# A change to a kernel

A Trainium2 kernel in raw Bass. Each change is traced through the code before it is run; then its result is given, and at the end why.

## The inputs

From the reference program:

~~~python
D_MODEL = 1024
BATCH = 1
SEQ = 512
DEPTH = 2
CHUNK = 64
HEAD_DIM = 64
ROPE_THETA = 10000.0
EPS = 1e-6
NEG = -1e30
SWA_WINDOW = 128
SWA_CHUNKS = SWA_WINDOW // CHUNK
SWA_Q_HEADS = 8
SWA_KV_HEADS = 2
SWA_GROUP = SWA_Q_HEADS // SWA_KV_HEADS
SWA_WIDTH = SWA_Q_HEADS * HEAD_DIM
SWA_KV_WIDTH = SWA_KV_HEADS * HEAD_DIM
SSM_WIDTH = 256
SSM_GROUP_CH = 16
SSM_GROUPS = SSM_WIDTH // SSM_GROUP_CH
SSM_STATE = 64
SSM_DT_MIN = 1e-3
SSM_DT_MAX = 1e-1
FOX_HEADS = 4
FOX_WIDTH = FOX_HEADS * HEAD_DIM
FOX_BLOCK = 128
MIX_WIDTH = SWA_WIDTH + SSM_WIDTH + FOX_WIDTH
D_FF = 2816
IN_SIZES = (SWA_WIDTH, SWA_KV_WIDTH, SWA_KV_WIDTH, SSM_WIDTH, FOX_WIDTH, FOX_WIDTH, FOX_WIDTH, FOX_HEADS)
IN_WIDTH = sum(IN_SIZES)
IN_SPLITS = tuple(int(s) for s in np.cumsum(IN_SIZES)[:-1])
MIX_SPLITS = (SWA_WIDTH, SWA_WIDTH + SSM_WIDTH)
kernel_name = "hymba_swa_s5_fox_macaron_trunk"
~~~

The reference program's inputs, by name, type and shape:

~~~text
x: float32 [1, 512, 1024]
norm_gains: float32 [2, 6, 1024]
ffn1_gate: float32 [2, 1024, 2816]
ffn1_up: float32 [2, 1024, 2816]
ffn1_down: float32 [2, 2816, 1024]
w_in: float32 [2, 1024, 1796]
swa_sinks: float32 [2, 8]
ssm_lambda_re: float32 [2, 16, 64]
ssm_lambda_im: float32 [2, 16, 64]
ssm_log_dt: float32 [2, 16]
ssm_b_re: float32 [2, 16, 64, 16]
ssm_b_im: float32 [2, 16, 64, 16]
ssm_c_re: float32 [2, 16, 16, 64]
ssm_c_im: float32 [2, 16, 16, 64]
ssm_d: float32 [2, 256]
ssm_glu_w: float32 [2, 256, 256]
ssm_glu_b: float32 [2, 256]
fox_f_bias: float32 [2, 4]
mix_norm_gain: float32 [2, 1024]
w_out: float32 [2, 1024, 1024]
ffn2_gate: float32 [2, 1024, 2816]
ffn2_up: float32 [2, 1024, 2816]
ffn2_down: float32 [2, 2816, 1024]
~~~

## The kernel

This version passes the check below. Parts that the changes do not touch are left out, as marked.

~~~python
from contextlib import ExitStack
import numpy as np
import concourse.bass as bass
from concourse import mybir
F32 = mybir.dt.float32
F32R = mybir.dt.float32r
BF16 = mybir.dt.bfloat16
I32 = mybir.dt.int32
ALU = mybir.AluOpType
ACT = mybir.ActivationFunctionType
AX = mybir.AxisListType
P = 128
SEQ = 512
D_MODEL = 1024
DEPTH = 2
N_MLOAD = 2
D_FF = 2816
KD = D_MODEL // P
KF = D_FF // P
KH = KF // 2
TOK = SEQ // P
HD = 64
SWA_HEADS, FOX_HEADS = 8, 4
SWA_PAIRS, FOX_PAIRS = SWA_HEADS // 2, FOX_HEADS // 2
QA0, KA0, VA0, US0, QC0, KC0, VC0, FC0, IN_W = 0, 512, 640, 768, 1024, 1280, 1536, 1792, 1796
STATES = 64
ST = 16 * STATES // P
EPS = 1e-6
NEG = -1e30
SCALE = HD ** -0.5
LAG_N, LAG_T, LAG_PV = 2, 3, 4
PROBS = 3
CL = 8
NCH = SEQ // CL
GROUPS = 16
# ... lines 36 to 45 stand in the diff
U_GU1 = 0
U_DOWN1 = U_GU1 + N_GU
U_IN = U_DOWN1 + N_DOWN
# ... lines 49 to 51 left out
U_LAYER = U_DOWN2 + N_DOWN
# ... lines 53 to 90 left out
def ahead(s, i):
    pi = s % 3
# ... lines 93 to 100 left out
def last_item(pr):
    return (pr + 1) * TOK if pr < SWA_PAIRS else SWA_PAIRS * TOK + (pr - SWA_PAIRS + 1) * 2 * TOK
K_ID, K_CAUSAL, K_SWA, K_COS, K_SIN = 0, 128, 256, 512, 1024
K_ALL = 1536
# ... lines 105 to 111 stand in the diff
    k = np.arange(P)[None, :]
    t[:, K_ID:K_ID + P] = np.eye(P, dtype=np.float32)
    t[:, K_CAUSAL:K_CAUSAL + P] = np.where(k <= q, 0.0, NEG)
    t[:, K_SWA:K_SWA + P] = np.where((q < 64) & (k >= 64), 0.0, NEG)
    t[:, K_SWA + P:K_SWA + 2 * P] = np.where((q < 64) & (k >= 64), NEG, 0.0)
    inv = (np.float32(10000.0) ** (-np.arange(0, HD, 2, dtype=np.float32) / np.float32(HD))).astype(np.float32)
    ang = np.arange(SEQ, dtype=np.float32)[:, None] * inv[None, :]
# ... lines 119 to 123 left out
def build(nc, x, norm_gains, ffn1_gate, ffn1_up, ffn1_down, w_in, swa_sinks, lam_re, lam_im, log_dt,
# ... lines 125 to 131 left out
    with ExitStack() as ctx:
        def sb(name, shape, dt=F32):
            return ctx.enter_context(nc.sbuf_tensor(name, shape, dt))
        def sem(name):
            return ctx.enter_context(nc.semaphore(name))
        hT = sb("hT", [P, KD, SEQ])
        xl = sb("xl", [P, KD, SEQ], F32R)
        with ExitStack() as alias:
            yF = alias.enter_context(nc.sbuf_tensor("yF", [P, KD, SEQ], F32))
        xh = sb("xh", [P, KD, SEQ], F32R)
        raw = sb("raw", [P, RAW_SLOTS, KH, P])
# ... lines 143 to 147 left out
        sig = sb("sig", [P, 2, SEQ])
        full = sb("full", [P, 2, SEQ])
# ... lines 150 to 152 left out
        prm = sb("prm", [P, R_A])
        ident = sb("ident", [P, P])
        identb = sb("identb", [P, P], BF16)
        maskb = sb("maskb", [P, K_COS - K_CAUSAL], BF16)
        ones = sb("ones", [P, P])
        eps_t = sb("eps_t", [P, 1])
        ln_t = sb("ln_t", [P, 1])
        sinks = sb("sinks", [P, DEPTH, SWA_HEADS])
        nsinks = sb("nsinks", [P, DEPTH, SWA_HEADS])
        fbias = sb("fbias", [P, DEPTH])
        ssm = sb("ssm", [P, 18, DEPTH * ST])
        dskT = sb("dskT", [P, GROUPS])
        rotc = sb("rotc", [P, 2, ST, NCH])
        dec = sb("dec", [P, ST, NCH])
        wk = sb("wk", [P, 5, ST])
        stat = sb("stat", [P, PROBS, 8])
# ... lines 169 to 174 stand in the diff
            at("hh_head", [P, H_FREE, SEQ])
            bbd = at("bbd", [P, 2, ST, CL, 16])
            prod = at("prod", [P, 2, ST, CL, 16])
# ... lines 178 to 201 left out
        with ExitStack() as alias:
            cmat = alias.enter_context(nc.sbuf_tensor("cmat", [P, 2, ST, P], F32))
# ... lines 204 to 223 left out
        ps = [ctx.enter_context(nc.psum_tensor(f"ps{b}", [P, SEQ], F32)) for b in range(8)]
        S_BANK, PT_BANK, PV_BANK, Y_BANK = (2, 3), 4, 0, (5, 7)
        SET_BANK = (4, 5)
        BU_BANK, POST_BANK, PRE_BANK = (6, 7), 6, 7
        DOWN = (4, 5)
        GLU_BANK = (5, 7)
        BRANCH = ((6, 0, 3, 4 * P), (5, 4, 5, 2 * P), (7, 6, 7, 2 * P))
# ... lines 231 to 233 left out
        unit_done = sem("unit_multiplied")
# ... lines 235 to 246 left out
        h_new = sem("residual_tile_ready")
# ... lines 248 to 256 left out
        x_hi = sem("input_tile_hi_ready")
        x_rdy = sem("input_tile_split_ready")
        dve_c = sem("vector_step")
        act_c = sem("scalar_step")
        pool_c = sem("pool_step")
# ... lines 262 to 268 stand in the diff
        s_set2 = sem("params_transposed")
        s_xt = sem("input_transposed")
        s_ssm = sem("ssm_scalars_ready")
        s_act0 = sem("ssm_function_done")
# ... lines 273 to 332 left out
        def w_high(slot, k0, k1):
            return wh[:, slot, k0:k1, :] if slot < SPLIT_SLOTS else (whx, whq, whr)[slot - SPLIT_SLOTS][:, k0:k1, :]
        def w_low(slot, k0, k1):
            return wl[:, slot, k0:k1, :] if slot < SPLIT_SLOTS else (wlx, wlq, wlr)[slot - SPLIT_SLOTS][:, k0:k1, :]
        def w_tile(high, slot, k):
# ... lines 338 to 356 stand in the diff
                sp.dma_start(dst, src).then_inc(landed[slot], 16)
# ... lines 358 to 364 stand in the diff
                with sp.Fori(0, KD // 2) as j:
                    for i in range(4):
                        rows = slice((i % 2) * KH * P, (i % 2 + 1) * KH * P)
                        load(l * U_LAYER + j * 4 + base_down + i, i, raw[:, i, :, :],
                             down[bass.ds(l, 1), rows, bass.ds(j * (2 * P) + (i // 2) * P, P)]
                             .rearrange("a (k p) f -> p (a k) f", p=P))
            def mixer_params(l):
                sp.wait_ge(y_used, l * (3 * KD) + KD + 2)
                sp.dma_start(view2(cosr[:, :, :]), const[:, K_COS:K_ALL]).then_inc(m_load, 16)
                sp.dma_start(gluw[:, :, :], glu_w[bass.ds(l, 1)].rearrange("a (k p) n -> p (a k) n", p=P)).then_inc(m_load, 16)
# ... lines 375 to 391 left out
            for t in range(TOK):
                sp.wait_ge(s_rowc, TOK + t + 1)
                sp.dma_start(out[0, t * P:(t + 1) * P, :],
                             yF[:, 2 * t:2 * t + 2, :].rearrange("p a n -> p (a n)")).then_inc(s_out, 16)
            sp.wait_ge(s_out, 16 * TOK)
# ... lines 397 to 415 stand in the diff
                return pe.matmul(bank, w_tile(False, slot, kw), xh[:, kx, :], start=False, stop=last)
            def unit_x(n, slot, bank, k0=0, nk=KD):
                pe.wait_ge(w_split, n + RAW_SLOTS + 1)
                for k in range(nk):
                    mm = three(bank, slot, k, k0 + k, k0 + k == 0, k0 + k == KD - 1)
# ... lines 421 to 429 stand in the diff
                            pe.wait_ge(w_split, cols[u][0] + RAW_SLOTS + 1)
                    for k in ks:
                        pe.wait_ge(x_hi, xn * KD + k + 1)
                        for u in us_:
                            bank = ps[u][:, :]
                            pe.matmul(bank, w_tile(True, cols[u][1], k), xh[:, k, :], start=(k == 0), stop=False)
                            pe.matmul(bank, w_tile(False, cols[u][1], k), xh[:, k, :], start=False, stop=False)
                        pe.wait_ge(x_rdy, xn * KD + k + 1)
                        for u in us_:
                            mm = pe.matmul(ps[u][:, :], w_tile(True, cols[u][1], k), xl[:, k, :], start=False, stop=(k == KD - 1))
                            if k == KD - 1:
                                mm.then_inc(unit_done, cols[u][2])
            def pre_norm(s):
                pe.wait_ge(sq_sum, (s + 1) * (KD - 1))
                pe.matmul(ps[PRE_BANK][:, :], ones[:, :], acc[:, :], start=True, stop=True).then_inc(pre_mm, 1)
# ... lines 445 to 454 left out
            def ssm_matrix(l, step):
                if step >= 2:
                    pe.wait_ge(z_ev, l * STEPS + step - 1)
                bank = ps[SET_BANK[step % 2]]
                if step == 0:
                    pe.wait_ge(z_bc, (l + 1) * (16 * 9))
                    for ri in range(2):
                        for T in range(2):
                            mm = pe.transpose(bank[:, (ri * 2 + T) * P:(ri * 2 + T + 1) * P], cnat[:, ri, T, :], ident[:, :])
                elif step <= 4:
                    pe.wait_ge(z_vd, l * 12 + 6)
                    ri, th = (step - 1) // 2, (step - 1) % 2
                    for t in range(4):
                        mm = pe.transpose(bank[:, t * P:(t + 1) * P],
                                          bbd[:, ri, th * 4 + t, :, :].rearrange("p i c -> p (i c)"), ident[:, :])
                else:
                    pe.wait_ge(z_ev, l * STEPS + step)
                    for t in range(ST):
                        for ri in range(2):
                            for h in range(2):
                                r = slice(64 * h, 64 * h + 64)
                                mm = pe.matmul(ps[SET_BANK[h]][:, t * 16:t * 16 + 16],
                                               bbd[r, ri, t, :, :].rearrange("p i c -> p (i c)"),
                                               cT[r, ri, t, :], start=(ri == 0), stop=(ri == 1), skip_group_check=True)
                                if t == ST - 1 and ri == 1 and h == 0:
                                    mm.then_inc(g_mm, 1)
                mm.then_inc(z_mm, 1)
            def ffn(l, base_gu, base_down, f_ffn, d_base):
                pi = 2 * f_ffn
                tiles = l * (2 * KF) + f_ffn * KF
# ... lines 485 to 490 stand in the diff
                    unit_x(n0 + u, gu_slot(u), ps[2 * gu_pair(u // 2) + u % 2][:, :])
                def four(j, step_of, first=False):
                    for i in range(4):
                        if i % 2 == 0:
                            pe.wait_ge(gu_free, tiles + 3 + i // 2 if first else j * 2 + (tiles + i // 2 + 1))
# ... lines 496 to 498 left out
                def steps(j):
# ... lines 500 to 508 left out
                def down_pair(j, peeled):
                    for i in range(4):
# ... lines 511 to 518 left out
                        for k in range(KH):
# ... lines 520 to 522 left out
                            mm = pe.matmul(bank, wl[:, slot, k, :], Hh[:, f, :], start=False, stop=(f == KF - 1))
# ... lines 524 to 528 left out
            def mixer(l):
# ... lines 530 to 540 left out
                def project_half(m, half):
# ... lines 542 to 546 left out
                    for k in range(half * (KD // 2), (half + 1) * (KD // 2)):
                        mm = three(ps[b][:, :], in_slot(u), k, k, k == 0, k == KD - 1)
                    if half:
                        mm.then_inc(unit_done, 1)
                def values(v):
# ... lines 552 to 554 left out
                    for t in range(TOK):
                        mm = pe.transpose(ps[PT_BANK][:, t * P:(t + 1) * P], vT[:, t * P:(t + 1) * P], ident[:, :])
                    mm.then_inc(vt_mm, 1)
                def ssm_in():
# ... lines 559 to 561 left out
                    for t in range(ST):
                        for h in range(2):
                            for ri in range(2):
                                mm = pe.matmul(ps[BU_BANK[ri]][64 * h:64 * h + 64, t * NCH:(t + 1) * NCH],
# ... lines 566 to 630 left out
                def attend(n):
# ... lines 632 to 640 left out
                    for a in (range(2) if kind == "swa" else [h % 2]):
                        for b, kt in enumerate(keys):
# ... lines 643 to 646 left out
                            mm = pe.matmul(ps[PV_BANK][64 * a:64 * a + 64, i * P:(i + 1) * P], v,
# ... lines 648 to 661 left out
                def glu():
                    pe.wait_ge(y_ld, (l + 1) * 16)
                    for m in range(2):
                        for k in range(2):
                            mm = pe.matmul(ps[GLU_BANK[m]][:, :], gluw[:, k, m * P:(m + 1) * P], us[:, k, :],
                                           start=(k == 0), stop=(k == 1))
                        mm.then_inc(gl_mm, 1)
                def out_part(d0, ks):
                    n = l * U_LAYER + U_OUT + d0
                    for k in ks:
# ... lines 672 to 679 left out
                        for d in (d0, d0 + 1):
                            mm = three(ps[out_bank(d)][:, :], out_slot(d), k, k, k == 0, k == KD - 1)
# ... lines 682 to 734 left out
            for half in range(2):
                pe.wait_ge(h_new, KD + DEPTH * 3 * KD - (4 if half == 0 else 0))
                for t in range(TOK):
                    for k in range(4):
                        mm = pe.transpose(ps[2 * t + half][:, k * P:(k + 1) * P],
                                          hT[:, 4 * half + k, t * P:(t + 1) * P], ident[:, :])
# ... lines 741 to 761 stand in the diff
                act.activation(w_high(slot, k0, nk), raw[:, slot4, 0:nk - k0, :], ACT.Copy).then_inc(w_hi, 1)
            def split_unit(n, slot, nk=KD, occupant=2, k0=0):
                split(n, n // 4, n % 4, slot, nk, occupant, k0)
            def split_ahead(s, i):
                n, slot, k0, k1, since = ahead(s, i)
                split_unit(n, slot, k1, since, k0)
            def root(total, width, r, lns, ln_count, done):
                act.activation(r, total, ACT.Ln, bias=eps_t[:, :], scale=1.0 / width).then_inc(lns, 1)
                act.wait_ge(lns, ln_count)
                act.activation(r, r, ACT.Exp, scale=-0.5).then_inc(done, 1)
            def post_norm(s):
                if s + 1 < 3 * DEPTH:
                    for i in third(s + 1):
                        split_ahead(s + 1, i)
                act.wait_ge(post_sum, s + 1)
                root(ps[POST_BANK][:, :], D_MODEL, rstd[:, :], ln_rdy, s * 2 + 2, post_r)
                if s + 1 < 3 * DEPTH:
# ... lines 779 to 792 stand in the diff
                split_ahead(s, fourth(s) + 2)
            def square_out(dn, last_unit, bank):
                act.wait_ge(unit_done, last_unit + SPLIT_SLOTS + 1)
                act.wait_ge(y_used, dn + 1)
                act.activation(sq[:, bank % 2, :], ps[bank][:, :], ACT.Square).then_inc(sq_rdy, 1)
            def ssm_matrix(l, step):
                act.wait_ge(z_mm, l * STEPS + step + 1)
                bank = ps[SET_BANK[step % 2]]
                if step == 0:
                    for ri in range(2):
                        for h in range(2):
                            r = slice(64 * h, 64 * h + 64)
                            src = bank[r, ri * 2 * P:(ri + 1) * 2 * P].rearrange("p (t g c) -> p t g c", g=2, c=16)
                            last = act.activation(cT[r, ri, :, :], src[:, :, h, :], ACT.Copy, scale=-1.0 if ri else 1.0)
                            last.then_inc(z_ev if ri and h else act_c, 1)
                elif step <= 4:
                    if step == 2:
                        act.wait_ge(z_zero, (l + 1) * 64)
                    if step >= 3:
                        act.wait_ge(z_st[step % 2], l * 32 + 16)
                    act.activation(evict[:, step % 2, :], bank[:, :], ACT.Copy).then_inc(z_ev, 1)
                else:
                    act.wait_ge(g_mm, l + 1)
                    for h in range(2):
                        act.activation(resp[:, :, :].rearrange("p (t h) c -> p t h c", h=2)[:, :, h, :],
                                       ps[SET_BANK[h]][:, 0:P].rearrange("p (t c) -> p t c", c=16),
                                       ACT.Copy).then_inc(z_ev if h else act_c, 1)
            def ffn(l, base_gu, base_down, f_ffn, d_base):
                def sigmoid(fn, between=None):
# ... lines 822 to 825 left out
                    act.activation(e, e, ACT.Exp, scale=-1.0).then_inc(si_a, 1)
                    act.wait_ge(si_a, fn * 4 + 2)
                    act.activation(e, e, ACT.Ln, bias=ones[:, 0:1]).then_inc(si_a, 1)
# ... lines 829 to 831 left out
                    act.activation(e, e, ACT.Exp).then_inc(si_a, 1)
                def high(fn, b, f_slice):
                    act.wait_ge(h_full, fn + 1)
                    act.activation(Hh[:, f_slice, :], full[:, b:b + 1, :], ACT.Copy).then_inc(h_hi, 1)
                tiles = l * (2 * KF) + f_ffn * KF
                n0 = l * U_LAYER + base_gu
                for f in range(4):
                    sigmoid(tiles + f, (lambda: split_unit(n0 + 6 + f, gu_slot(6 + f))) if f else None)
                    if f == 0:
                        act.wait_ge(unit_done, n0 + 3 + SPLIT_SLOTS + 1)
                        high(tiles, 0, bass.ds(0, 1))
                        split_unit(n0 + 6, gu_slot(6))
                    if f:
# ... lines 845 to 850 stand in the diff
                            sigmoid(f + tiles)
                        else:
# ... lines 853 to 860 stand in the diff
                if f_ffn == 0:
                    for j in range(3, SET_J):
                        four(j, steps(j), 0, l + 1 if j == SET_J - 1 else None)
                with act.Fori(3 if f_ffn else SET_J, KF // 2) as j:
                    four(j, {})
                fn = tiles + KF - 1
# ... lines 867 to 883 left out
            def mixer(l):
# ... lines 885 to 947 left out
                def square(d):
                    if d < 4:
                        src = qa[:, d, :]
                        act.wait_ge(o_free, l * N_PAIRS + d + 1)
                    elif d < 6:
                        src = yB[:, d - 4, :]
                        act.wait_ge(gl_v, l * 6 + d + 1)
                    else:
                        src = qf[:, 2 * (d - 6), :]
# ... lines 957 to 966 left out
                def branch_root(b):
                    bank, _, _, width = BRANCH[b]
# ... lines 969 to 976 left out
                for s in range(N_ITEMS + LAG_PV):
# ... lines 978 to 998 left out
                    if s - 1 in GELU_AT:
                        T = GELU_AT.index(s - 1)
# ... lines 1001 to 1019 left out
                n = l * U_LAYER + U_OUT
                for d in range(KD):
                    for i in SPLIT_BEHIND.get(d, ()):
                        split_unit(n + i, out_slot(i), KD, {4: 3, 5: 5}.get(i, 2))
                    if d == 7:
# ... lines 1025 to 1033 stand in the diff
                post_norm(l * 3)
                pre_norm(l * 3 + 1)
                mixer(l)
                post_norm(l * 3 + 1)
# ... lines 1038 to 1040 left out
            for half in range(2):
                for t in range(TOK):
                    act.wait_ge(s_row, half * TOK + t + 1)
                    if half == 0 and t == 0:
                        act.wait_ge(h_new, KD + DEPTH * 3 * KD)
                    act.activation(yF[:, 2 * t + half, :], ps[2 * t + half][:, :], ACT.Copy).then_inc(s_rowc, 1)
        @block.vector
        def _(dve):
            V = nc.vector
            steps = [0]
            def link(ins):
                steps[0] += 1
                ins.then_inc(dve_c, 1)
                dve.wait_ge(dve_c, steps[0])
            dve.sem_inc(w_split, RAW_SLOTS)
            dve.sem_inc(gu_free, 2)
            dve.sem_inc(y_used, 2)
            dve.sem_inc(proj_free[0], 1)
            dve.sem_inc(proj_free[1], 1)
# ... lines 1060 to 1117 stand in the diff
                                w_high(slot, k0, nk).bitcast(F32), ALU.subtract).then_inc(w_split, 1)
            def low_unit(n, slot, nk=KD, k0=0):
                low(n, n % 4, slot, nk, k0)
            def low_ahead(s, i):
                n, slot, k0, k1, _ = ahead(s, i)
                low_unit(n, slot, k1, k0)
            def x_low(s, d):
                l, pi = s // 3, s % 3
                dve.wait_ge(x_hi, (l * 4 + STAGE_X[pi]) * KD + d + 1)
                V.scalar_tensor_tensor(xl[:, d, :], hT[:, d, :], prm[:, bass.ds(l * 48 + STAGE_GAIN[pi] * KD + d, 1)],
                                       xh[:, d, :].bitcast(F32), ALU.mult, ALU.subtract).then_inc(x_rdy, 1)
            def pre_sum(s):
                for d in range(KD):
                    dve.wait_ge(psq, s * KD + d + 1)
                    if d == 1:
                        V.tensor_tensor(acc[:, :], sq[:, 0, :], sq[:, 1, :], ALU.add).then_inc(sq_sum, 1)
                    elif d:
                        dve.wait_ge(sq_sum, s * (KD - 1) + d - 1)
                        V.tensor_tensor(acc[:, :], acc[:, :], sq[:, d % 2, :], ALU.add).then_inc(sq_sum, 1)
# ... lines 1137 to 1167 left out
            def ffn(l, base_gu, base_down, f_ffn, d_base, post_gain):
# ... lines 1169 to 1190 left out
                tiles = l * (2 * KF) + f_ffn * KF
# ... lines 1192 to 1270 left out
            def mixer(l):
# ... lines 1272 to 1424 left out
                for s_ in range(N_ITEMS + LAG_N):
# ... lines 1426 to 1438 left out
                    if s_ in GELU_AT:
                        T = GELU_AT.index(s_)
# ... lines 1441 to 1446 left out
                    if s_ - 2 in GELU_AT:
                        T = GELU_AT.index(s_ - 2)
# ... lines 1449 to 1463 left out
                    if s_ in ADD_AT:
                        d = ADD_AT[s_]
                        dve.wait_ge(b_sq, l * KD + d + 1)
                        if d in (1, 5):
                            if d == 5:
                                dve.wait_ge(b_mm, l * 4 + 1)
                            V.tensor_tensor(acc[:, :], sq[:, 0, :], sq[:, 1, :], ALU.add).then_inc(b_add, 1)
                        else:
                            dve.wait_ge(b_add, l * 4 + d - 1)
                            V.tensor_tensor(acc[:, :], acc[:, :], sq[:, d % 2, :], ALU.add).then_inc(b_add, 1)
# ... lines 1474 to 1484 left out
                for d in range(KD - 1):
                    for i in SPLIT_BEHIND.get(d, ()):
                        low_unit(l * U_LAYER + U_OUT + i, out_slot(i))
                    out_tile(l, l * (3 * KD) + KD + d, yM[:, d, :], d, 1.0, out_bank(d), 3, d == 0)
# ... lines 1489 to 1498 stand in the diff
                mixer(l)
                post_norm(l * 3 + 1, lambda d: yM[:, d, :])
                ffn(l, U_GU2, U_DOWN2, 1, 2 * KD, 5)
                post_norm(l * 3 + 2, lambda d: yF[:, d, :])
        @block.gpsimd
        def _(pool):
            G = nc.gpsimd
            def await_(semaphore, value):
                pool.wait_ge(semaphore, value)
                pool.sem_inc(pool_gate, 1)
# ... lines 1509 to 1511 left out
            pool.dma_start(fbias[P - FOX_HEADS:P, :], fox_f_bias.rearrange("l h -> h l"),
                           allow_slow_non_contiguous=True).then_inc(s_small, 16)
            pool.dma_start(sinks[:, :, :].rearrange("p l h -> p (l h)"),
                           swa_sinks.rearrange("l h -> (l h)").unsqueeze(0).to_broadcast([P, DEPTH * SWA_HEADS]))\
                .then_inc(s_small, 16)
            n = [1]
            def settle(ins):
                n[0] += 1
                ins.then_inc(pool_c, 1)
                await_(pool_c, n[0])
# ... lines 1522 to 1529 left out
            def square_wk():
                G.tensor_tensor(wk[:, 2:4, :], wk[:, 0:2, :], wk[:, 0:2, :], ALU.mult)
                settle(G.tensor_tensor(wk[:, 4, :], wk[:, 0, :], wk[:, 1, :], ALU.mult))
                G.tensor_tensor(wk[:, 0, :], wk[:, 2, :], wk[:, 3, :], ALU.subtract)
                settle(G.tensor_tensor(wk[:, 1, :], wk[:, 4, :], wk[:, 4, :], ALU.add))
            def wk_wide(w):
                return [wk[:, i, :].unsqueeze(2).to_broadcast([P, ST, w]) for i in range(2)]
            def pair(t, sl):
# ... lines 1538 to 1547 stand in the diff
                        pool.dma_start(bnat[64 * g:64 * g + 64, ri, :, :],
                                       b[l].rearrange("(t g) s c -> g s t c", g=2)[g]).then_inc(z_bc, 16)
                        pool.dma_start(cnat[:, ri, :, 64 * g:64 * g + 64],
                                       c[l].rearrange("(T g) c s -> (g c) T s", T=2)).then_inc(z_bc, 16)
                pool.dma_start(dskT[P - 16:P, :], d_skip[l].rearrange("(g c) -> c g", c=16),
                               allow_slow_non_contiguous=True).then_inc(z_bc, 16)
                settle(G.memset(evict[:, 0, :], 0.0))
# ... lines 1555 to 1561 stand in the diff
                settle(G.tensor_tensor(wk[:, 1, :], ssm[:, MAG, lt], ssm[:, SN, lt], ALU.mult))
                G.memset(pw_b[:, 0, :, CL - 1:CL], 1.0)
                G.memset(pw_b[:, 1, :, CL - 1:CL], 0.0)
                for ri in range(2):
                    last = G.tensor_copy(pw_c[:, ri, :, 0:1], wk[:, ri, :].unsqueeze(2))
                settle(last)
# ... lines 1568 to 1572 left out
                await_(z_bc, (l + 1) * (16 * 9))
                z = [ssm[:, i, lt].unsqueeze(2).to_broadcast([P, ST, 16]) for i in (ZR, ZI)]
                times([bbar[:, ri, :, :] for ri in range(2)], [bnat[:, ri, :, :] for ri in range(2)], z, *scratch(16))
                pool.sem_inc(z_bb, 1)
# ... lines 1577 to 1611 left out
            for l in range(DEPTH):
# ... lines 1613 to 1637 left out
                pool.sem_inc(hs_rdy, 1)
                await_(o_mm, l + 1)
                await_(sy_mm, l + 1)
                G.memset(kf[HD:HD + 2, :, :], 1.0)
                settle(G.memset(qf[HD:HD + 2, :, :], 1.0))
                await_(cum_rdy, l + 1)
                for h in range(FOX_HEADS):
                    r = P - FOX_HEADS + h
                    pool.dma_start(qf[HD:HD + 1, h, :], full[r:r + 1, 0, :]).then_inc(aug_ld, 16)
                    pool.dma_start(kf[HD + 1:HD + 2, h, :], full[r:r + 1, 1, :]).then_inc(aug_ld, 16)
                await_(gl_v, l * 6 + 4)
# ... lines 1649 to 1651 left out
                await_(y_st, (l + 1) * (16 * CL))
                pool.dma_start(us[:, :, :], mix_y[l].rearrange("m p n -> p m n")).then_inc(y_ld, 16)
EXP_LN_SET = 6
# ... lines 1655 to 1660 stand in the diff
ADD_AT = {14: 1, 17: 2, 21: 3, 24: 5}
GELU_AT = (6, 9)
PROJECT_AT = {0: 9, 4: 10, 8: 11, 12: 12, 16: 13, 19: 14}
# ... lines 1664 to 1680 left out
    args.append(nc.dram_tensor("const", (P, K_ALL), F32, kind="ExternalInput").ap())
# ... lines 1682 to 1685 left out
~~~

## The check

Each version is built for the chip and then run in the instruction-level simulator with its race detector on. The run must end, and the outputs must be finite and agree with the reference within bounds. A version can fail by a data race, a semaphore race, a deadlock, NaN or inf, wrong values, a read of memory that it has not written, or a refusal by the build. The simulator fills memory that was never written with NaN and refuses most reads of bytes that still belong to an earlier tile.

## Change 1, to the kernel above

~~~diff
--- before.py
+++ after.py
@@ -36,10 +36,15 @@
 H_FREE = 13
 STEPS = 6
 STEP_UNIT = {12: 0, 18: 1, 19: 2, 20: 3, 21: 4, 23: 5}
-POWER_AT = 10
+POWER_AT = 12
 SET_J = 8
 FIRST = (((0,), (0, 1, 2)), ((1,), (0, 1, 2)), ((0, 1), (3,)), ((2,), (0, 1, 2, 3)), ((3,), (0, 1, 2, 3)),
          ((4,), (0, 1, 2, 3)), ((5,), (0, 1, 2, 3)), ((6, 7), (0,)), ((6, 7), (1,)), ((6, 7), (2,)), ((6, 7), (3,)))
+FIRST0 = (((0,), (0,)), ((0,), (1,)), ((1,), (0, 1)), ((0, 1), (2,)), ((2,), (0, 1, 2)), ((3,), (0, 1, 2)),
+          ((0, 1, 2, 3), (3,)), ((4,), (0, 1, 2, 3)), ((5,), (0, 1, 2, 3)),
+          ((6, 7), (0,)), ((6, 7), (1,)), ((6, 7), (2,)), ((6, 7), (3,)))
+X_TURN = {3: 4, 4: 5, 5: 6, 6: 7}
+P_TURN = 9
 GELU_C = float(np.sqrt(2.0 / np.pi))
 RAW_SLOTS, SPLIT_SLOTS = 4, 2
 N_GU, N_DOWN, N_IN, N_OUT = 2 * KF, 2 * KD, 16, KD
@@ -105,7 +110,7 @@
 R_GAIN, R_MIX, R_GLUB = 0, 96, 112
 R_A = 116
 R_LRE, R_LIM, R_LDT = 0, 16, 32
-R_B = 48
+R_B, R_C = 48, 68
 def constants():
     t = np.zeros((P, K_ALL), np.float32)
     q = np.arange(P)[:, None]
@@ -169,6 +174,10 @@
         with ExitStack() as inside:
             Hh = inside.enter_context(nc.sbuf_tensor("Hh", [P, KF, SEQ], F32R))
             Hl = inside.enter_context(nc.sbuf_tensor("Hl", [P, KF, SEQ], F32R))
+        with ExitStack() as alias:
+            alias.enter_context(nc.sbuf_tensor("par_head", [P, 8, SEQ], F32))
+            par = alias.enter_context(nc.sbuf_tensor("par", [P, 2, SEQ], F32))
+            maskf = alias.enter_context(nc.sbuf_tensor("maskf", [P, K_COS - K_CAUSAL], F32))
         with ExitStack() as setup:
             def at(name, shape):
                 return setup.enter_context(nc.sbuf_tensor(name, shape, F32))
@@ -262,7 +271,8 @@
         sp_gate = sem("sync_gate")
         pool_gate = sem("pool_gate")
         s_in = sem("params_landed")
-        s_in2 = sem("input_rows_landed")
+        s_in2 = [sem(f"input_half{i}_landed") for i in range(2)]
+        s_par = sem("late_params_landed")
         s_small = sem("sinks_and_bias_landed")
         s_set = sem("params_spread")
         prm_rdy = sem("params_in_columns")
@@ -338,19 +348,23 @@
             return (w_high if high else w_low)(slot, k, k + 1).rearrange("p a n -> p (a n)")
         @block.sync
         def _(sp):
-            sp.dma_start(yF[:, :, :].rearrange("p (t a) n -> p t (a n)", t=TOK),
-                         x[0].rearrange("(t p) d -> p t d", p=P)).then_inc(s_in2, 16)
+            x_rows = yF[:, :, :].rearrange("p (t a) n -> p t a n", t=TOK)
+            def x_half(i):
+                sp.dma_start(x_rows[:, :, i, :],
+                             x[0].rearrange("(t p) d -> p t d", p=P)[:, :, i * SEQ:(i + 1) * SEQ]).then_inc(s_in2[i], 16)
+            x_half(0)
+            sp.dma_start(par[0:96, 0, 0:P], norm_gains.rearrange("l g (k p) -> (l g k) p", p=P)).then_inc(s_in, 16)
             sp.dma_start(ident[:, :], const[:, K_ID:K_ID + P]).then_inc(s_in, 16)
-            sp.dma_start(sig[0:96, 0, 0:P], norm_gains.rearrange("l g (k p) -> (l g k) p", p=P)).then_inc(s_in, 16)
-            sp.dma_start(sig[R_MIX:R_MIX + 16, 0, 0:P], mix_gain.rearrange("l (k p) -> (l k) p", p=P)).then_inc(s_in, 16)
-            sp.dma_start(sig[R_GLUB:R_GLUB + 4, 0, 0:P], glu_b.rearrange("l (k p) -> (l k) p", p=P)).then_inc(s_in, 16)
-            sp.dma_start(sig[R_LRE:R_LRE + 16, 1, 0:P],
-                         lam_re.rearrange("l (t g) s -> (l t) (g s)", g=2)).then_inc(s_in, 16)
-            sp.dma_start(sig[R_LIM:R_LIM + 16, 1, 0:P],
-                         lam_im.rearrange("l (t g) s -> (l t) (g s)", g=2)).then_inc(s_in, 16)
-            sp.dma_start(sig[R_LDT:R_LDT + 16, 1, P:P + 2],
-                         log_dt.rearrange("l (t g) -> (l t) g", g=2)).then_inc(s_in, 16)
-            sp.dma_start(full[:, 0, 0:K_COS - K_CAUSAL], const[:, K_CAUSAL:K_COS]).then_inc(s_in, 16)
+            def late_params():
+                sp.dma_start(par[R_LRE:R_LRE + 16, 1, 0:P],
+                             lam_re.rearrange("l (t g) s -> (l t) (g s)", g=2)).then_inc(s_par, 16)
+                sp.dma_start(par[R_LIM:R_LIM + 16, 1, 0:P],
+                             lam_im.rearrange("l (t g) s -> (l t) (g s)", g=2)).then_inc(s_par, 16)
+                sp.dma_start(par[R_LDT:R_LDT + 16, 1, P:P + 2],
+                             log_dt.rearrange("l (t g) -> (l t) g", g=2)).then_inc(s_par, 16)
+                sp.dma_start(par[R_B:R_B + 16, 1, 0:P], mix_gain.rearrange("l (k p) -> (l k) p", p=P)).then_inc(s_par, 16)
+                sp.dma_start(par[R_B + 16:R_C, 1, 0:P], glu_b.rearrange("l (k p) -> (l k) p", p=P)).then_inc(s_par, 16)
+                sp.dma_start(maskf[:, :], const[:, K_CAUSAL:K_COS]).then_inc(s_par, 16)
             def load(n, slot, dst, src):
                 sp.wait_ge(w_split, n + 1)
                 sp.sem_inc(sp_gate, 1)
@@ -358,7 +372,14 @@
             def columns(w, l, c0):
                 return w[bass.ds(l, 1), :, c0].rearrange("a (k p) f -> p (a k) f", p=P)
             def ffn_loads(l, base_gu, base_down, gate, up, down):
-                with sp.Fori(0, KF // 2) as j:
+                first = l == 0 and base_gu == U_GU1
+                if first:
+                    for i in range(4):
+                        if i == 2:
+                            x_half(1)
+                        load(i, i, raw[:, i, 0:KD, :], columns((gate, up)[i % 2], l, slice(i // 2 * P, i // 2 * P + P)))
+                    late_params()
+                with sp.Fori(1 if first else 0, KF // 2) as j:
                     for i in range(4):
                         load(l * U_LAYER + j * 4 + base_gu + i, i, raw[:, i, 0:KD, :],
                              columns((gate, up)[i % 2], l, bass.ds(j * (2 * P) + (i // 2) * P, P)))
@@ -397,19 +418,27 @@
         @block.tensor
         def _(pe):
             pe.sem_inc(unit_done, SPLIT_SLOTS)
-            pe.wait_ge(s_in, 16 * 8)
-            pe.wait_ge(s_in2, 16)
-            for k in range(KD):
-                if k == 7:
-                    pe.wait_ge(h_new, 1)
+            pe.wait_ge(dve_c, 1)
+            for _ in range(SPIN_START):
+                pe.matmul(ps[0][:, 0:P], ones[:, :], ones[:, :], start=True, stop=True, skip_group_check=True)
+            def turn_x(k):
+                if k >= 4:
+                    pe.wait_ge(s_in2[1], 16)
+                    pe.wait_ge(x_hi, k - 3)
+                    pe.wait_ge(h_new, k - 3)
+                    pe.wait_ge(x_rdy, k - 3)
                 for t in range(TOK):
-                    mm = pe.transpose(ps[1 + k % 7][:, t * P:(t + 1) * P],
+                    mm = pe.transpose(ps[4 + k % 4][:, t * P:(t + 1) * P],
                                       yF[:, 2 * t + k // 4, (k % 4) * P:(k % 4 + 1) * P], ident[:, :])
                 mm.then_inc(s_xt, 1)
-                if k == 0:
-                    pe.wait_ge(s_set, 1)
-                    pe.transpose(ps[0][:, 0:R_A], sig[0:R_A, 0, 0:P], ident[0:R_A, 0:R_A]).then_inc(s_set2, 1)
-                    pe.transpose(ps[0][:, P:P + R_B], sig[0:R_B, 1, 0:P], ident[0:R_B, 0:R_B]).then_inc(s_set2, 1)
+            def turn_params():
+                pe.wait_ge(s_set, 1)
+                pe.transpose(ps[5][:, 0:R_C], par[0:R_C, 1, 0:P], ident[0:R_C, 0:R_C]).then_inc(s_set2, 1)
+            pe.wait_ge(s_in, 16 * 2)
+            pe.transpose(ps[3][:, 0:96], par[0:96, 0, 0:P], ident[0:96, 0:96]).then_inc(s_set2, 1)
+            pe.wait_ge(s_in2[0], 16)
+            for k in range(4):
+                turn_x(k)
             def three(bank, slot, kw, kx, first, last):
                 pe.matmul(bank, w_tile(True, slot, kw), xh[:, kx, :], start=first, stop=False)
                 pe.matmul(bank, w_tile(True, slot, kw), xl[:, kx, :], start=False, stop=False)
@@ -421,9 +450,14 @@
                 mm.then_inc(unit_done, 1)
             def first_four(cols, xn, s):
                 seen = set()
-                for step, (ks, us_) in enumerate(FIRST):
-                    if step == len(FIRST) - 2:
+                order = FIRST if s else FIRST0
+                for step, (ks, us_) in enumerate(order):
+                    if step == len(order) - 2:
                         pre_norm(s)
+                    if s == 0 and step in X_TURN:
+                        turn_x(X_TURN[step])
+                    if s == 0 and step == P_TURN:
+                        turn_params()
                     for u in us_:
                         if u not in seen:
                             seen.add(u)
@@ -485,6 +519,8 @@
                 n0 = l * U_LAYER + base_gu
                 pe.wait_ge(gu_free, tiles + 2)
                 first_four([(n0 + i, gu_slot(i), 1) for i in range(4)], l * 4 + STAGE_X[pi], l * 3 + pi)
+                if tiles == 0:
+                    pe.wait_ge(prm_rdy, 2)
                 for u in range(4, 8):
                     if u == 6:
                         pe.wait_ge(pre_r, l * 3 + pi + 1)
@@ -741,21 +777,17 @@
                     mm.then_inc(s_row, 1)
         @block.scalar
         def _(act):
-            for k in range(KD):
-                act.wait_ge(s_xt, k + 1)
-                act.activation(hT[:, k, :], ps[1 + k % 7][:, :], ACT.Copy).then_inc(h_new, 1)
-            act.activation(maskb[:, :], full[:, 0, 0:K_COS - K_CAUSAL], ACT.Copy).then_inc(act_c, 1)
-            act.activation(identb[:, :], ident[:, :], ACT.Copy).then_inc(act_c, 1)
-            act.wait_ge(s_ssm, 1)
-            act.activation(ssm[:, 3, :], ssm[:, 2, :], ACT.Exp).then_inc(s_act0, 1)
-            act.wait_ge(s_ssm, 2)
-            act.activation(ssm[:, 4, :], ssm[:, 4, :], ACT.Exp).then_inc(s_act0, 1)
-            act.wait_ge(s_ssm, 3)
-            act.activation(ssm[:, 8, :], ssm[:, 7, :], ACT.Sin).then_inc(s_act0, 1)
-            act.activation(ssm[:, 9, :], ssm[:, 7, :], ACT.Sin, scale=0.5).then_inc(s_act0, 1)
-            act.add_instruction(mybir.InstLoadActFuncSet(name=nc.get_next_instruction_name(),
-                                                         act_func_set_id=EXP_LN_SET))
-            act.activation(ln_t[:, :], eps_t[:, :], ACT.Ln).then_inc(act_c, 1)
+            def ssm_functions():
+                act.wait_ge(s_ssm, 2)
+                act.activation(ssm[:, 4, :], ssm[:, 4, :], ACT.Exp).then_inc(s_act0, 1)
+                act.wait_ge(s_ssm, 3)
+                act.activation(ssm[:, 8, :], ssm[:, 7, :], ACT.Sin).then_inc(s_act0, 1)
+                act.activation(ssm[:, 9, :], ssm[:, 7, :], ACT.Sin, scale=0.5).then_inc(s_act0, 1)
+                act.add_instruction(mybir.InstLoadActFuncSet(name=nc.get_next_instruction_name(),
+                                                             act_func_set_id=EXP_LN_SET))
+                act.activation(ln_t[:, :], eps_t[:, :], ACT.Ln).then_inc(act_c, 1)
+                act.activation(maskb[:, :], maskf[:, :], ACT.Copy).then_inc(act_c, 1)
+                act.activation(identb[:, :], ident[:, :], ACT.Copy).then_inc(act_c, 1)
             def split(n, q, slot4, slot, nk, occupant=2, k0=0):
                 act.wait_ge(landed[slot4], q * 16 + 16)
                 act.wait_ge(unit_done, n + SPLIT_SLOTS + 1 - occupant)
@@ -779,14 +811,18 @@
                     split_ahead(s + 1, fourth(s + 1))
             def pre_norm(s):
                 l, pi = s // 3, s % 3
-                for d in range(KD):
+                for d in range(KD if s else 0):
                     act.wait_ge(h_new, s * KD + d + 1)
                     act.activation(xh[:, d, :], hT[:, d, :], ACT.Copy,
                                    scale=prm[:, bass.ds(l * 48 + STAGE_GAIN[pi] * KD + d, 1)]).then_inc(x_hi, 1)
                 for d in range(KD):
+                    if s == 0:
+                        act.wait_ge(h_new, d + 1)
                     if d >= 2:
                         act.wait_ge(sq_sum, s * (KD - 1) + max(1, d - 2))
                     act.activation(sq[:, d % 2, :], hT[:, d, :], ACT.Square).then_inc(psq, 1)
+                if s == 0:
+                    ssm_functions()
                 split_ahead(s, fourth(s) + 1)
                 act.wait_ge(pre_mm, s + 1)
                 root(ps[PRE_BANK][:, :], D_MODEL, rstd[:, :], ln_rdy, s * 2 + 1, pre_r)
@@ -845,6 +881,8 @@
                         high(tiles + f, f % 2, bass.ds(f, 1))
                 def four(j, step_of, i0=0, free=None):
                     for i in range(i0, 4):
+                        if i in step_of:
+                            ssm_matrix(l, step_of[i])
                         split(j * 4 + (n0 + i), j + n0 // 4, i, gu_slot(4 + i), KD)
                         f = j * 2 + (i // 2 - 1)
                         if i % 2 == 0:
@@ -853,8 +891,6 @@
                             if i == 1 and free is not None:
                                 act.wait_ge(z_done, free)
                             high(f + tiles, 1 - i // 2, bass.ds(f, 1))
-                        if i in step_of:
-                            ssm_matrix(l, step_of[i])
                 def steps(j):
                     return {u + 3 - 4 * j: step for u, step in STEP_UNIT.items()} if f_ffn == 0 else {}
                 four(2, steps(2), 2)
@@ -1025,9 +1061,18 @@
                         split_ahead(l * 3 + 2, 0)
                         split_ahead(l * 3 + 2, 1)
                     square_out(l * (3 * KD) + KD + d, n + d, out_bank(d))
+            def x_start(k):
+                act.wait_ge(s_xt, k + 1)
+                act.activation(xh[:, k, :], ps[4 + k % 4][:, :], ACT.Copy, scale=prm[:, k:k + 1]).then_inc(x_hi, 1)
+            split_ahead(0, 0)
             act.wait_ge(prm_rdy, 1)
-            for i in range(4):
-                split_ahead(0, i)
+            for k in range(KD):
+                x_start(k)
+                if k < 4:
+                    if k != 2:
+                        split_ahead(0, (1, 2, 0, 3)[k])
+            act.wait_ge(s_ssm, 1)
+            act.activation(ssm[:, 3, :], ssm[:, 2, :], ACT.Exp).then_inc(s_act0, 1)
             for l in range(DEPTH):
                 pre_norm(l * 3)
                 ffn(l, U_GU1, U_DOWN1, 0, 0)
@@ -1060,58 +1105,47 @@
             V.memset(ones[:, :], 1.0).then_inc(dve_c, 1)
             V.memset(eps_t[:, :], EPS).then_inc(dve_c, 1)
             steps[0] += 2
-            dve.wait_ge(s_in, 16 * 8)
-            link(V.tensor_copy(sig[R_LDT:R_LDT + 16, 1, 0:P].rearrange("p (g s) -> p g s", g=2),
-                               sig[R_LDT:R_LDT + 16, 1, P:P + 2].unsqueeze(2).to_broadcast([16, 2, STATES])))
-            dve.sem_inc(s_set, 1)
-            dve.wait_ge(s_set2, 2)
-            link(V.tensor_copy(prm[:, :], ps[0][:, 0:R_A]))
+            dve.wait_ge(s_set2, 1)
+            link(V.tensor_copy(prm[:, 0:96], ps[3][:, 0:96]))
             dve.sem_inc(prm_rdy, 1)
             (LR, LI, LDT, DT, MAG, TH, KK, RR, SN, SH, CS, ABR, ABI, T1, T2, DEN, ZR, ZI) = range(18)
             def s(i):
                 return ssm[:, i, :]
             def tt(o, a, b, op):
                 link(V.tensor_tensor(s(o), s(a), s(b), op))
-            link(V.tensor_scalar(s(LR), ps[0][:, P + R_LRE:P + R_LRE + 16], -1e-4, None, ALU.min))
-            link(V.tensor_copy(s(LI), ps[0][:, P + R_LIM:P + R_LIM + 16]))
-            link(V.tensor_copy(s(LDT), ps[0][:, P + R_LDT:P + R_LDT + 16]))
-            dve.sem_inc(s_ssm, 1)
-            dve.wait_ge(s_small, 32)
-            link(V.tensor_scalar(nsinks[:, :, :], sinks[:, :, :], -1.0, None, ALU.mult))
-            dve.wait_ge(s_act0, 1)
-            tt(MAG, LR, DT, ALU.mult)
-            dve.sem_inc(s_ssm, 1)
-            tt(TH, LI, DT, ALU.mult)
-            link(V.tensor_scalar(s(KK).bitcast(I32), s(TH), 1.0 / (2 * np.pi), None, ALU.mult))
-            link(V.tensor_copy(s(T1), s(KK).bitcast(I32)))
-            C1 = 6.28125
-            C2 = float(np.round((2 * np.pi - C1) * 2.0 ** 20) / 2.0 ** 20)
-            C3 = float(2 * np.pi - C1 - C2)
-            for c in (C1, C2, C3):
-                link(V.scalar_tensor_tensor(s(TH), s(T1), -c, s(TH), ALU.mult, ALU.add))
-            PI = float(np.nextafter(np.float32(np.pi), np.float32(0)))
-            link(V.tensor_scalar(s(RR), s(TH), PI, -PI, ALU.min, ALU.max))
-            dve.sem_inc(s_ssm, 1)
-            dve.wait_ge(s_act0, 4)
-            tt(T1, SH, SH, ALU.mult)
-            link(V.tensor_scalar(s(CS), s(T1), -2.0, 1.0, ALU.mult, ALU.add))
-            tt(ABR, MAG, CS, ALU.mult)
-            tt(ABI, MAG, SN, ALU.mult)
-            link(V.tensor_scalar(s(ABR), s(ABR), -1.0, None, ALU.add))
-            tt(T1, LR, LR, ALU.mult)
-            tt(T2, LI, LI, ALU.mult)
-            tt(DEN, T1, T2, ALU.add)
-            link(V.reciprocal(s(DEN), s(DEN)))
-            tt(T1, ABR, LR, ALU.mult)
-            tt(T2, ABI, LI, ALU.mult)
-            tt(T1, T1, T2, ALU.add)
-            tt(ZR, T1, DEN, ALU.mult)
-            tt(T1, ABI, LR, ALU.mult)
-            tt(T2, ABR, LI, ALU.mult)
-            tt(T1, T1, T2, ALU.subtract)
-            tt(ZI, T1, DEN, ALU.mult)
-            dve.sem_inc(s_ssm, 1)
-            setup = steps[0]
+            def spread():
+                dve.wait_ge(s_par, 16 * 6)
+                link(V.tensor_copy(par[R_LDT:R_LDT + 16, 1, 0:P].rearrange("p (g s) -> p g s", g=2),
+                                   par[R_LDT:R_LDT + 16, 1, P:P + 2].unsqueeze(2).to_broadcast([16, 2, STATES])))
+                dve.sem_inc(s_set, 1)
+            def ssm_scalars():
+                dve.wait_ge(s_set2, 2)
+                link(V.tensor_copy(s(LDT), ps[5][:, R_LDT:R_LDT + 16]))
+                dve.sem_inc(s_ssm, 1)
+                link(V.tensor_scalar(s(LR), ps[5][:, R_LRE:R_LRE + 16], -1e-4, None, ALU.min))
+                link(V.tensor_copy(s(LI), ps[5][:, R_LIM:R_LIM + 16]))
+                link(V.tensor_copy(prm[:, 96:R_A], ps[5][:, R_B:R_C]))
+                dve.sem_inc(prm_rdy, 1)
+                tt(T1, LR, LR, ALU.mult)
+                tt(T2, LI, LI, ALU.mult)
+                tt(DEN, T1, T2, ALU.add)
+                link(V.reciprocal(s(DEN), s(DEN)))
+                dve.wait_ge(s_small, 32)
+                link(V.tensor_scalar(nsinks[:, :, :], sinks[:, :, :], -1.0, None, ALU.mult))
+                dve.wait_ge(s_act0, 1)
+                tt(MAG, LR, DT, ALU.mult)
+                dve.sem_inc(s_ssm, 1)
+                tt(TH, LI, DT, ALU.mult)
+                link(V.tensor_scalar(s(KK).bitcast(I32), s(TH), 1.0 / (2 * np.pi), None, ALU.mult))
+                link(V.tensor_copy(s(T1), s(KK).bitcast(I32)))
+                C1 = 6.28125
+                C2 = float(np.round((2 * np.pi - C1) * 2.0 ** 20) / 2.0 ** 20)
+                C3 = float(2 * np.pi - C1 - C2)
+                for c in (C1, C2, C3):
+                    link(V.scalar_tensor_tensor(s(TH), s(T1), -c, s(TH), ALU.mult, ALU.add))
+                PI = float(np.nextafter(np.float32(np.pi), np.float32(0)))
+                link(V.tensor_scalar(s(RR), s(TH), PI, -PI, ALU.min, ALU.max))
+                dve.sem_inc(s_ssm, 1)
             def low(n, slot4, slot, nk, k0=0):
                 dve.wait_ge(w_hi, n + 1)
                 V.tensor_tensor(w_low(slot, k0, nk), raw[:, slot4, 0:nk - k0, :],
@@ -1489,10 +1523,21 @@
                 low_ahead(l * 3 + 2, 0)
                 low_ahead(l * 3 + 2, 1)
                 out_last(l, l * (3 * KD) + KD + 7, yM[:, 7, :], 7, 1.0, out_bank(7), 3)
-            for i in range(4):
-                low_ahead(0, i)
-            for d in range(KD):
-                x_low(0, d)
+            def x_start(k):
+                src = ps[4 + k % 4][:, :]
+                dve.wait_ge(s_xt, k + 1)
+                V.tensor_copy(hT[:, k, :], src).then_inc(h_new, 1)
+                dve.wait_ge(x_hi, k + 1)
+                V.scalar_tensor_tensor(xl[:, k, :], src, prm[:, k:k + 1], xh[:, k, :].bitcast(F32),
+                                       ALU.mult, ALU.subtract).then_inc(x_rdy, 1)
+            low_ahead(0, 0)
+            for k in range(KD):
+                x_start(k)
+                if k in (0, 1, 3):
+                    low_ahead(0, (1, 2, 0, 3)[k])
+                if k == 4:
+                    spread()
+            ssm_scalars()
             for l in range(DEPTH):
                 ffn(l, U_GU1, U_DOWN1, 0, 0, 1)
                 post_norm(l * 3, lambda d: yF[:, d, :])
@@ -1538,10 +1583,29 @@
                 return [t[:, ri, :, sl] for ri in range(2)]
             def scratch(w):
                 return [ptmp[:, i, 0:ST * w].rearrange("p (t w) -> p t w", w=w) for i in range(2)]
+            def ssm_products():
+                def s(i):
+                    return ssm[:, i, :]
+                def tt(o, a, b, op):
+                    settle(G.tensor_tensor(s(o), s(a), s(b), op))
+                await_(s_ssm, 3)
+                await_(s_act0, 4)
+                tt(T1, SH, SH, ALU.mult)
+                settle(G.tensor_scalar(s(CS), s(T1), -2.0, 1.0, ALU.mult, ALU.add))
+                tt(ABR, MAG, CS, ALU.mult)
+                tt(ABI, MAG, SN, ALU.mult)
+                settle(G.tensor_scalar(s(ABR), s(ABR), -1.0, None, ALU.add))
+                tt(T1, ABR, LR, ALU.mult)
+                tt(T2, ABI, LI, ALU.mult)
+                tt(T1, T1, T2, ALU.add)
+                tt(ZR, T1, DEN, ALU.mult)
+                tt(T1, ABI, LR, ALU.mult)
+                tt(T2, ABR, LI, ALU.mult)
+                tt(T1, T1, T2, ALU.subtract)
+                tt(ZI, T1, DEN, ALU.mult)
             def ssm_setup(l):
                 lt = slice(l * ST, (l + 1) * ST)
-                if l:
-                    await_(unit_done, l * U_LAYER + SPLIT_SLOTS)
+                await_(unit_done, l * U_LAYER + SPLIT_SLOTS + 1 - (1 if l else 0))
                 settle(G.memset(dskT[96:P, :], 0.0))
                 for ri, (b, c) in enumerate(((b_re, c_re), (b_im, c_im))):
                     for g in range(2):
@@ -1555,7 +1619,7 @@
                 for i in range(4):
                     pool.dma_start(ssm_t[l].rearrange("p g m -> p (g m)")[:, i * SEQ:(i + 1) * SEQ], evict[:, 0, :]).then_inc(z_zero, 16)
                 if l == 0:
-                    await_(s_ssm, 4)
+                    ssm_products()
                 else:
                     await_(pre_r, l * 3 + 1)
                 G.tensor_tensor(wk[:, 0, :], ssm[:, MAG, lt], ssm[:, CS, lt], ALU.mult)
@@ -1655,6 +1719,7 @@
 SPLIT_BEHIND = {0: (4, 5), 4: (6,), 5: (7,)}
 OUT_SPLIT_AT = {21: 0, 22: 1, 30: 2, 31: 3}
 OUT_AT = {26: (0,), 27: (1,), 28: (2,), 29: (3,), 31: (4,), 32: (5,)}
+SPIN_START = 12
 SPIN_HOLE, SPIN_AT = 18, {3: 12}
 SQUARE_AT = {12: 0, 13: 1, 16: 2, 20: 3, 22: 4, 23: 5, 28: 6}
 SUM_AT = {21: 0, 24: 1}
~~~

### Trace

1. The hunks in order.
 - Constants: `POWER_AT` 10→12; new `FIRST0` (13 steps), `X_TURN`, `P_TURN = 9`, `R_C = 68`.
 - Allocation: `par` and `maskf` placed over rows 8 to 10 of `Hh`.
 - Semaphores: `s_in2` becomes two, `s_par` is new.
 - Sync: x arrives in two halves into `yF`. Gains and `ident` count on `s_in`; the late parameters count on `s_par`; the first four weight loads are peeled.
 - Tensor: spin matmuls in `ps[0]`, gains turned into `ps[3]`, `turn_x(k)` into banks 4 to 7 and partly inside `first_four`, `turn_params` into `ps[5]`, a wait on `prm_rdy` 2.
 - Scalar: hT copies removed, `ssm_functions` moved, `x_start(k)` writes `xh` straight from PSUM, `ssm_matrix` moved before the split in `four`.
 - Vector: `x_start(k)` writes `hT` and `xl`; the scalar setup is split into `spread` and `ssm_scalars`.
 - Gpsimd: `ssm_products` on `ssm`, one new wait on `unit_done`. Last, `SPIN_START = 12`.

2. Spin: `pe.wait_ge(dve_c, 1)` before reading `ones`. The first increment of `dve_c` is on `V.memset(ones...)`, and the second comes later on the same engine, whose queue is strict FIFO. The matmuls write `ps[0]`, and unit 0 later starts there with `start=True` on the same engine. This closes.

3. Gains: `pe.wait_ge(s_in, 16 * 2)` matches two DMAs of 16. The transpose writes `ps[3][:, 0:96]`. Vector waits `s_set2` 1, copies, links, then increments `prm_rdy`. Does unit 3 overwrite `ps[3]` early? It first appears at `FIRST0` step 6, behind `pe.wait_ge(x_hi, ...)`; Scalar produces `x_hi` only after `act.wait_ge(prm_rdy, 1)`. That line closes it.

4. `par` and `maskf`: `par_head` takes rows 0 to 7, `par` rows 8 and 9, `maskf` half of row 10; the setup tensors begin at row 13 (`H_FREE`). The late values reach `s_par` with six DMAs, and `spread` waits 96. PE reads the late values in `par` after `s_set`. Scalar's `maskb` copy follows `s_ssm`, which Vector raised after `s_set2` 2. Scalar writes `Hh` row 8 later on its own queue. Closed for the printed writers.

5. Progress, run by hand. SP issues loads 0 and 1, then `x_half(1)`, loads 2 and 3, then `late_params`. PE runs `turn_x` 0 to 3, then steps 0 to 2 (k = 0, 1 for units 0 and 1), then `turn_x(4)` before step 3. Scalar splits unit 0, then runs `x_start(0)`, split 1, `x_start(1)`, split 2, `x_start(2)`, `x_start(3)`, split 3; Vector follows the same order. At step 6 `turn_x(7)` needs counts of 4, which exist. `turn_params` at step 9 needs `s_set`, raised after Vector's `x_start(4)`, which needs only `turn_x(4)`. `pre_norm` stands at step 11. No cycle appears on the printed lines.

6. Bank reuse: `turn_x(5)` fills bank 5 and `turn_params` overwrites it at step 9. Step 8 has k = 5 and waits `x_hi` 6 and `x_rdy` 6, so both readers of bank 5 have finished. Bank 7 before `pre_norm`: step 9 waits for k = 7. Both close.

7. Who owns the bytes of `yF`? The lines are `xl = sb("xl", ...)`, then `with ExitStack() as alias: yF = alias.enter_context(...[P, KD, SEQ], F32)`, after which the block ends and `xh = sb("xh", [P, KD, SEQ], F32R)` is allocated. Leaving the context frees the space, so `xh` begins where `yF` began, and the sizes match: 8 × 512 × 4 = 16384 bytes per partition. Row k of `xh` is row k of `yF`. The later uses fit: `post_norm` consumes `yF[:, d, :]` before `xh[:, d, :]` is rewritten behind `h_new`.

8. In the old code all eight transposes were copied to `hT` by Scalar (`act.wait_ge(s_xt, k + 1)`, to 8) before Scalar wrote any `xh`, so the overlap was harmless. Those waits are gone. Now for k = 0: Scalar's `x_start(0)` waits `s_xt` 1 and writes `xh[:, 0, :]`. PE's `turn_x(1)`, `turn_x(2)` and `turn_x(3)` read `yF[:, 2 * t + k // 4, ...]`, which for t = 0 is `yF[:, 0, 128:512]`, the same row. Does another wait hold Scalar back? `prm_rdy` 1 comes from the `ps[3]` transpose, issued before any `turn_x`; `split_ahead(0, 0)` waits on a landed weight and on preset `unit_done`. Nothing makes `x_start(0)` wait for `s_xt` 4. This is an unordered write against reads.

9. For k = 1 the overlap meets a DMA too. `x_half(1)` writes rows 1, 3, 5, 7 of `yF`. `x_start(1)` writes `xh[:, 1, :]` after `s_xt` 2, with no wait on `s_in2[1]`; PE takes that wait only in `turn_x(4)`, later. The two writes are unordered. The damage goes beyond timing: step 2 waits `x_hi` 2 before `turn_x(4)` runs, so row 1 has already been rewritten, or the DMA has overwritten `xh`. One of the two users must get wrong data. For k = 7, the last trip, `turn_x(7)` has finished, so row 7 alone is clean by then.

10. A second place: `src = ps[4 + k % 4]` is read by Vector (`V.tensor_copy(hT...)`) after `s_xt` k + 1, and Scalar reads the same bank after the same count. Nothing separates them. The Trainium skill's PSUM page states that two engines on one bank and quadrant at once raise a collision, reads against reads included. Whether the simulator flags that pair is not shown, but it has the same kind as step 8.

11. Gpsimd: `ssm_products` uses `T1`, `SH`, `LR`, `DEN` and others; the printed Gpsimd code already uses `MAG`, `SN`, `ZR`, but the lines defining them are left out. All operands are SBUF fp32. Counts `s_ssm` 3 and `s_act0` 4 match the three and four increments. `settle` orders each step. In `four`, moving `ssm_matrix` keeps its `z_mm` wait; its PE neighbours are left out.

12. Ranking: the overlap of `yF` and `xh` comes first, at the opening tiles; its missing order exists on every schedule, and the race detector should report it before any output is compared. Wrong values would follow as a consequence. The forecast is a data race between `x_start` writing `xh` and the transposes, or the second x DMA, using `yF`.

Verdict before the run: it fails with a data race (chance of passing: 8 in 100).

### Result

The version failed with a data race.

~~~text
RaceCondition: Single-core race (core 0)
WRITE(xh) without proper synchronization with prior op READ(yF) which is PE instruction #18, but this WRITE is only synchronized with PE instructions through #17.
Prior Instruction I-636 :  PE Matmult out=[dt.float32@ps5_set:[[512, 128], [1, 128]]] in=[dt.float32@ident_set:[[128, 128], [1, 128]], dt.float32@yF_set+128:[[4096, 128], [1, 128]]] start_tensor_calc=True stop_tensor_calc=True is_transpose=True tile_size=(128, 128) tile_position=(0, 0) 
Current Instruction I-7452 : ACT Activation wait:S[input_transposed]>=1 out=[dt.float32r@xh_set:[[4096, 128], [1, 512]]] in=[dt.float32@ps4_set:[[512, 128], [1, 512]], 0, dt.float32@prm_set:[[116, 128], [1, 1]], 0] func=ActivationFunctionType.Copy  update:S[input_tile_hi_ready]++1
~~~

## Trying a fix

Steps 7 and 8 found it: PE instruction #18, a transpose reading `yF+128` into `ps5`, is `turn_x(1)`, while the write of `xh` waits only for `input_transposed` 1. The input needs bytes outside `xh`; equally large `par_head` offers them. Step 10's paired bank reads are ordered too.

~~~diff
--- before.py
+++ after.py
@@ -176,5 +176,5 @@
             Hl = inside.enter_context(nc.sbuf_tensor("Hl", [P, KF, SEQ], F32R))
         with ExitStack() as alias:
-            alias.enter_context(nc.sbuf_tensor("par_head", [P, 8, SEQ], F32))
+            xin = alias.enter_context(nc.sbuf_tensor("xin", [P, KD, SEQ], F32))
             par = alias.enter_context(nc.sbuf_tensor("par", [P, 2, SEQ], F32))
             maskf = alias.enter_context(nc.sbuf_tensor("maskf", [P, K_COS - K_CAUSAL], F32))
@@ -349,5 +349,5 @@
         @block.sync
         def _(sp):
-            x_rows = yF[:, :, :].rearrange("p (t a) n -> p t a n", t=TOK)
+            x_rows = xin[:, :, :].rearrange("p (t a) n -> p t a n", t=TOK)
             def x_half(i):
                 sp.dma_start(x_rows[:, :, i, :],
@@ -430,5 +430,5 @@
                 for t in range(TOK):
                     mm = pe.transpose(ps[4 + k % 4][:, t * P:(t + 1) * P],
-                                      yF[:, 2 * t + k // 4, (k % 4) * P:(k % 4 + 1) * P], ident[:, :])
+                                      xin[:, 2 * t + k // 4, (k % 4) * P:(k % 4 + 1) * P], ident[:, :])
                 mm.then_inc(s_xt, 1)
             def turn_params():
@@ -1527,6 +1527,6 @@
                 src = ps[4 + k % 4][:, :]
                 dve.wait_ge(s_xt, k + 1)
+                dve.wait_ge(x_hi, k + 1)
                 V.tensor_copy(hT[:, k, :], src).then_inc(h_new, 1)
-                dve.wait_ge(x_hi, k + 1)
                 V.scalar_tensor_tensor(xl[:, k, :], src, prm[:, k:k + 1], xh[:, k, :].bitcast(F32),
                                        ALU.mult, ALU.subtract).then_inc(x_rdy, 1)
~~~

Both input halves now land in rows 0 to 7 of `Hh`, with no extra space. Scalar first writes row 0 there after unit 3 is done, which follows `turn_x(7)`; Gpsimd setup waits for unit 0. The moved `x_hi` wait makes no cycle, since Scalar produces `x_hi` k + 1 without `h_new` k + 1. A left-out early user of these rows, or another hidden race in the moved setup, remains the risk; a pass is likelier. Chance of passing: 78 in 100.

The patched version failed with a data race.

~~~text
RaceCondition: Single-core race (core 0)
READ(xin) without proper synchronization with prior op WRITE(whq) which is Activation instruction #8, but this READ is only synchronized with Activation instructions through #4.
Prior Instruction I-7467 : ACT Activation wait:S[unit_multiplied]>=2 out=[dt.float32r@whq_set:[[1024, 128], [1, 1024]]] in=[dt.float32@raw_set+4224:[[5632, 128], [1, 1024]], 0, 1, 0] func=ActivationFunctionType.Copy  update:S[weight_hi_ready]++1
Current Instruction I-673 :  PE Matmult wait:S[input_tile_split_ready]>=1 out=[dt.float32@ps4_set:[[512, 128], [1, 128]]] in=[dt.float32@ident_set:[[128, 128], [1, 128]], dt.float32@xin_set+512:[[4096, 128], [1, 128]]] start_tensor_calc=True stop_tensor_calc=True is_transpose=True tile_size=(128, 128) tile_position=(0, 0) 
~~~

### A second try, on top of the first

The first try named the right fault, and the race of `xh` against `yF` is no longer reported; its patch fell short because the new bytes were occupied. `whq` overlaps `xin` row 1. Activation instruction #8 is the split of unit 3: `raw+4224` is slot 3 of 1408 elements, and it follows three splits and four `x_start` writes. Its `unit_multiplied` 2 is the preset, so nothing holds it. PE reads `xin+512`, row 1, in `turn_x(4)`, ordered only through Scalar instruction #4, `x_start(1)`. The eight rows of `par_head` thus likely reserve early weight slots. The input needs rows free until `turn_x(7)`. Rows 13 to 20, held later by `bbd` and `prod`, serve: Gpsimd's setup starts after unit 0, whose count comes at step 9.

~~~diff
--- before.py
+++ after.py
@@ -176,7 +176,10 @@
             Hl = inside.enter_context(nc.sbuf_tensor("Hl", [P, KF, SEQ], F32R))
         with ExitStack() as alias:
-            xin = alias.enter_context(nc.sbuf_tensor("xin", [P, KD, SEQ], F32))
+            alias.enter_context(nc.sbuf_tensor("par_head", [P, 8, SEQ], F32))
             par = alias.enter_context(nc.sbuf_tensor("par", [P, 2, SEQ], F32))
             maskf = alias.enter_context(nc.sbuf_tensor("maskf", [P, K_COS - K_CAUSAL], F32))
+        with ExitStack() as alias:
+            alias.enter_context(nc.sbuf_tensor("xin_head", [P, H_FREE, SEQ], F32))
+            xin = alias.enter_context(nc.sbuf_tensor("xin", [P, KD, SEQ], F32))
         with ExitStack() as setup:
             def at(name, shape):
~~~

`bbd` and `prod` take 2048 elements each, together exactly the 4096 of `xin`, so no space is added. Their first writers likely follow Gpsimd's `z_bb`, hence unit 0 and every `turn_x`; Scalar reaches `Hh` row 13 only behind `z_done`. The early weight slots should lie in rows 0 to 7. A left-out tensor on rows 13 to 20, or a later fault in the moved scalar setup, could still fail; passing is likelier. Chance of passing: 75 in 100.

The patched version passed the check.

The pass confirms that `xin` on rows 13 to 20 races with nothing the simulator reached; the patched version was not run on a chip. The patch cures the overlap. The moved `x_hi` wait, untested alone, makes Vector's copy of `hT` follow Scalar's read of the bank; without it those two reads could collide on a chip, as step 10 argued. In the second cause, "nothing holds it" is false: `landed[3]` and Scalar's queue hold that split, though nothing orders it against `turn_x(4)`. Both placements guessed at left-out lines.

## Why change 1 failed

A write must be ordered after the earlier reads and writes of its bytes; the first message names a read. Formerly Scalar's waits on `s_xt`, up to 8, preceded every `xh` write. The first try's rule: bytes lent to a temporary tensor need ordering against every other holder.

A chip would be harmed: its engines are independent (Trainium skill, architecture page). Row 1 fails on any timing, since `x_half(1)` and `x_start(1)` both write it before `turn_x(4)` reads.

The trace in hindsight. The trace's forecast was right. Step 8, resting on the overlap found in step 7, decided it.

Step 4, "`maskf` half of row 10", is false: 512 − 128 = 384 of 512 floats, three quarters. Step 5's "needs only `turn_x(4)`" is false as written: Vector's `x_start(4)` also waits `x_hi` 5, and `spread` waits `s_par` 96 before it raises `s_set`; neither wait makes a cycle. Step 9, "row 7 alone is clean by then", is false: rows 4 and 6 are clean too, since only `turn_x(0)` to `turn_x(3)` read even rows and those precede `s_xt` 5 and 7.

Step 10's pair of reads is ordered in the patched version, where Vector waits `x_hi` k + 1 before either read of `src`. The first run stopped at the `xh` report and both later runs had the moved wait, so whether the simulator flags two reads in one bank stays open. The clause "it has the same kind as step 8" is false: step 8 sets a write against reads of the same bytes, step 10 two reads of one bank. Step 11 rests on left-out lines for the names `T1`, `SH` and `DEN`.

To carry over. When a change moves a write earlier or drops a wait in front of it, list every tensor that shares the written bytes, closed alias blocks included, and check the earlier readers and writers of those bytes, DMAs among them, against the waits and the queue order in front of the write. Before moving a tensor to other bytes, make the same list for the new bytes.
